# A change to a kernel

A Trainium2 kernel in raw Bass. Each change is traced through the code before it is run; then its result is given, and at the end why.

## The inputs

From the reference program:

~~~python
D_MODEL = 1024
BATCH = 1
SEQ = 2048
DEPTH = 1
DEC_BATCH = 8
DEC_SEQ = 4
PAST_LEN = 4096
PAGE_SIZE = 128
HEAD_DIM = 64
W_ATTN = D_MODEL // 2
N_HEADS_A = W_ATTN // HEAD_DIM
W_RG = D_MODEL - W_ATTN
N_RG_BLOCKS = 8
RG_BLOCK = W_RG // N_RG_BLOCKS
CONV_WIDTH = 4
RG_C = 8.0
Q_BLOCK = 128
N_GROUPS = 4
EXPERTS_PER_GROUP = 8
N_EXPERTS = N_GROUPS * EXPERTS_PER_GROUP
TOP_K = 2
D_EXPERT = D_MODEL // 2
EXPERT_BLOCK = 128
RMS_EPS = 1e-6
D_IN = 3 * W_ATTN + 2 * W_RG
SB_BIAS_NEAR = -2.0
SB_BIAS_FAR = -9.0
kernel_name = 'hymba_stickbreak_rglru_hmoe_step'
~~~

The reference program's inputs, by name, type and shape:

~~~text
x_prompt: float32 [1, 2048, 1024]
x_sample: float32 [8, 4, 1024]
cache_k: float32 [1, 320, 128, 8, 64]
cache_v: float32 [1, 320, 128, 8, 64]
state_conv: float32 [1, 8, 3, 512]
state_h: float32 [1, 8, 512]
page_table: int32 [8, 32]
c_prompt: float32 [1, 1024]
c_sample: float32 [8, 1024]
w_ada: float32 [1, 1024, 6144]
b_ada: float32 [1, 6144]
norm_mix: float32 [1, 1024]
norm_ffn: float32 [1, 1024]
w_in: float32 [1, 1024, 2560]
sb_bias: float32 [1, 8]
norm_attn: float32 [1, 8, 64]
conv_w: float32 [1, 4, 512]
conv_b: float32 [1, 512]
rg_wa: float32 [1, 8, 64, 64]
rg_ba: float32 [1, 512]
rg_wx: float32 [1, 8, 64, 64]
rg_bx: float32 [1, 512]
rg_lambda: float32 [1, 512]
norm_rg: float32 [1, 512]
w_out: float32 [1, 1024, 1024]
w_group: float32 [1, 1024, 4]
b_group: float32 [1, 4]
w_router: float32 [1, 1024, 32]
b_router: float32 [1, 32]
w1: float32 [1, 32, 1024, 512]
w3: float32 [1, 32, 1024, 512]
w2: float32 [1, 32, 512, 1024]
final_norm: float32 [1024]
~~~

## The kernel

This version passes the check below. Parts that the changes do not touch are left out, as marked.

~~~python
import math
from contextlib import ExitStack
import numpy as np
import concourse.bass as bass
from concourse import mybir
F32 = mybir.dt.float32
BF16 = mybir.dt.bfloat16
I32 = mybir.dt.int32
U32 = mybir.dt.uint32
ALU = mybir.AluOpType
ACT = mybir.ActivationFunctionType
AX_X = mybir.AxisListType.X
P = 128
D = 1024
KC = D // P
SEQ = 2048
BS, TS = 8, 4
NS = BS * TS
NTOK = SEQ + NS
# ... lines 20 to 22 left out
H, DH = 8, 64
WA = H * DH
WR = D - WA
FC = WR // P
CONV = 4
RGC = 8.0
NG, EPG = 4, 8
# ... lines 30 to 44 stand in the diff
NGRP = SEQ // GRP
TPG = GRP // P
NT = SEQ // P
NTL = NT + 1
SCALE = float(DH) ** -0.5
# ... lines 50 to 59 left out
def ds(start, size):
    return bass.ds(start, size)
class Kit:
    def __init__(self, nc, stack, clears=True):
        self.nc, self.stack, self.sems = nc, stack, []
        if clears:
            stack.callback(self.clear)
    def sb(self, name, shape, dt=F32):
        return self.stack.enter_context(self.nc.sbuf_tensor(name, shape, dt))
    def ps(self, name, shape, dt=F32):
        return self.stack.enter_context(self.nc.psum_tensor(name, shape, dt))
    def sem(self, name):
        self.sems.append(self.nc.alloc_semaphore(name=name))
        return self.sems[-1]
    def clear(self):
# ... lines 75 to 82 stand in the diff
def modulation_phase(nc, io, keep, sems):
    with ExitStack() as stack:
        k = Kit(nc, stack)
        vec_rows = k.sb("vec_rows", [NVEC, P])
# ... lines 87 to 101 left out
        s_vec, s_c, s_st, s_small, s_bias, s_x = (k.sem(f"p1_{n}") for n in ("vec", "c", "st", "small", "bias", "x"))
        s_xs, s_sqs, s_rss, s_xns, s_xTs = (k.sem(f"p1_{n}") for n in ("xs", "sqs", "rss", "xns", "xTs"))
        s_slab = [k.sem(f"p1_slab{c}") for c in range(KC)]
        s_id, s_csig, s_cs, s_pt, s_ct, s_mm, s_rows, s_turn, s_el, s_sq, s_rs = (
            k.sem(f"p1_{n}") for n in ("id", "csig", "cs", "pt", "ct", "mm", "rows", "turn", "el", "sq", "rs"))
        ident, ones, cT = keep["ident"], keep["ones"], keep["cT"]
# ... lines 108 to 111 left out
        with nc.Block() as block:
# ... lines 113 to 124 left out
            def _(pool):
# ... lines 126 to 130 left out
                pool.affine_select(out=ident[:, :], in_=ident[:, :], compare_op=ALU.not_equal, fill=1.0,
                                   base=0, pattern=[[-1, P]], channel_multiplier=1).then_inc(s_id, 1)
# ... lines 133 to 211 left out
                dve.tensor_copy(keep["h0"][:, :, :], ps_s[:, 96:128].rearrange("p (f n) -> p f n", f=FC))
# ... lines 213 to 270 left out
def emptied(n, engine):
    return sum(e == engine for _, e in JOBS[:n + 1])
def projection_phase(nc, io, keep, sems):
    with ExitStack() as stack:
        k = Kit(nc, stack)
        x_t, ssq, rstd = keep["x_t"], keep["ssq"], keep["rstd"]
        xnT, xr, xc, ra, ig, yb = (keep[n] for n in ("xnT", "xr", "xc", "ra", "ig", "yb"))
# ... lines 278 to 293 left out
        ident, ones, vecT, modT, w_in = (keep[n] for n in ("ident", "ones", "vecT", "modT", "w_in"))
# ... lines 295 to 309 left out
        rows = lambda name: io[name][0, 0].rearrange("(g j p) h d -> g p j (h d)", j=TPG, p=P)
# ... lines 311 to 313 left out
        with nc.Block() as block:
            @block.sync
            def _(sp):
# ... lines 317 to 326 left out
                for g in range(NGRP):
# ... lines 328 to 333 left out
                    def store(dst, src, sem, name):
                        wait_out(sp, name, g)
                        sp.dma_start(dst[g], src).then_inc(sem, 16)
# ... lines 337 to 535 left out
def sample_projection_phase(nc, io, keep, sems):
    with ExitStack() as stack:
# ... lines 538 to 541 left out
        xc, ra, ig, yb, gt, th, hs = (k.sb(f"{n}_s", [P, FC, NS]) for n in ("xc", "ra", "ig", "yb", "gt", "th", "hs"))
# ... lines 543 to 559 left out
        ident, ones, vecT, modT, w_in, cT = (keep[n] for n in ("ident", "ones", "vecT", "modT", "w_in", "cT"))
# ... lines 561 to 568 left out
        with nc.Block() as block:
# ... lines 570 to 664 left out
            def _(dve):
# ... lines 666 to 674 left out
                dve.tensor_copy(yb[:, :, :], part("yb"))
# ... lines 676 to 692 left out
                for pair in range(H // 2):
                    for half in range(2):
                        rows = slice(64 * half, 64 * half + 64)
# ... lines 696 to 717 left out
                for t in range(TS):
                    before = keep["h0"][:, :, :] if t == 0 else h4[:, :, :, t - 1]
# ... lines 720 to 740 left out
def attention_phase(nc, io, keep, sems):
# ... lines 742 to 750 left out
    def place(n):
        return divmod(n - FIRST, WINDOW) if n >= FIRST else (-1, 0)
    EVENTS = []
    for n in range(TICKS):
        unit, p = place(n)
# ... lines 756 to 770 left out
    with ExitStack() as stack:
        k = Kit(nc, stack)
        shared = keep["w13_0"][:, :, :, :].rearrange("p c a n -> p (c a n)")
# ... lines 774 to 777 left out
        zeros = k.sb("zeros", [P, D // 2])
# ... lines 779 to 796 left out
        o_row, o_sq = k.sb("o_row", [P, DH]), k.sb("o_sq", [P, DH])
        ssq = k.sb("s_ssq", [P, 2])
        zb = [k.ps(f"zb{i}", [P, GRP]) for i in range(3)]
        tb = [k.ps(f"tb{i}", [P, GRP]) for i in range(3)]
        ob = k.ps("ob", [P, 2, 2 * P])
        sob = k.ps("s_ob", [P, WA])
        s_set, s_z, s_lv, s_tk, s_in, s_sc, s_w, s_t, s_cd, s_ca, s_pv, s_o, s_fill = (
            k.sem(f"p4_{n}") for n in ("set", "z", "lv", "tk", "in", "sc", "w", "t", "cd", "ca", "pv", "o", "fill"))
        s_kq0, s_kq = k.sem("p4_kq_first"), [k.sem(f"p4_kq{i}") for i in range(2)]
        s_v = [k.sem(f"p4_v{i}") for i in range(2)]
        s_pg, s_small, s_vn, s_band, s_nb, s_sw, s_nw, s_spv, s_nv, s_so, s_os, s_rs, s_on = (
            k.sem(f"p5_{n}") for n in ("pg", "small", "vn", "band", "nb", "sw", "nw", "spv", "nv", "so", "os", "rs", "on"))
        s_kp = [k.sem(f"p5_k{i}") for i in range(2)]
        s_vp = [k.sem(f"p5_v{i}") for i in range(2)]
        ident, oT = keep["ident"], keep["oT"]
# ... lines 812 to 817 left out
        def turned(eng, *name):
            eng.wait_ge(s_t, EVENT[name] + 1)
        def copied(eng, *name):
            e = EVENT[name]
            engine = EVENTS[e][1]
            eng.wait_ge(s_ca if engine == "act" else s_cd, sum(other == engine for _, other in EVENTS[:e + 1]))
        def bank(*name):
            return tb[EVENT[name] % 3]
        def page(eng, which, dst, sem, u, j):
            first = (4 * (u // NY) + j) * NPAGES + (NY - 1 - u % NY) * PPC
            for i in range(PPC):
                number = eng.value_load(pages[0:1, first + i:first + i + 1], min_val=0, max_val=NPHYS - 1)
                eng.dma_start(dst[:, i, :], cache[which][ds(number, 1)].rearrange("a p n -> (a p) n")).then_inc(sem, 16)
        with nc.Block() as block:
            @block.sync
            def _(sp):
                def load(pair, start=0):
                    i, rows = pair % 2, slice(P * pair, P * pair + P)
                    if pair >= 2:
                        sp.wait_ge(s_z, 4 * PPI * (pair - 1))
                    sp.dma_start(qT[i][:, start:], io["qT_d"][rows, start:]).then_inc(s_kq[i], 16)
                    sp.dma_start(kT[i][:, start:], io["kT_d"][rows, start:]).then_inc(s_kq[i], 16)
                    if pair >= 2:
                        sp.wait_ge(s_pv, PPI * (pair - 1))
# ... lines 842 to 848 stand in the diff
                    if hb:
                        sp.wait_ge(s_nv, hb)
                    sp.dma_start(v_new[:, :], io["v_sample"][0, 4 * hb:4 * hb + 4].rearrange("b t h d -> (b t) (h d)")).then_inc(s_vn, 16)
# ... lines 852 to 854 left out
                load(0, GRP)
                for j in range(4):
                    at = slice(32 * j, 32 * j + 32)
                    sp.dma_start(gain[at, :], io["norm_attn"][0].unsqueeze(1).to_broadcast([H, TS, DH])).then_inc(s_small, 16)
                    sp.dma_start(bias[at, :], io["sb_bias"][0].unsqueeze(1).unsqueeze(2).to_broadcast([H, TS, 1])).then_inc(s_small, 16)
# ... lines 860 to 884 left out
                sp.dma_start(keep["rowsS"][:, :, :], io["mod_d"][1:, :].unsqueeze(1).to_broadcast([BS, TS, 4 * D])).then_inc(sems["rows"], 16)
                sp.dma_start(keep["rowsP"][:, :, :], io["mod_d"][0:1, :].to_broadcast([P, 4 * D])).then_inc(sems["rows"], 16)
                sp.wait_ge(s_spv, PPC * NU)
                sp.dma_start(keep["w_out"][:, 1, :, :], w_out_d[:, :, 512:1024]).then_inc(sems["w_out1"], 16)
                sp.wait_ge(s_fill, 48 * NE)
            @block.gpsimd
            def _(pool):
# ... lines 892 to 898 left out
                pool.affine_select(out=mask[:, :], in_=mask[:, :], compare_op=ALU.is_gt, fill=-1.0e30, base=0,
                                   pattern=[[-1, P]], channel_multiplier=1)
                pool.affine_select(out=identb[:, :], in_=identb[:, :], compare_op=ALU.not_equal, fill=1.0, base=0,
                                   pattern=[[-1, P]], channel_multiplier=1)
# ... lines 903 to 905 left out
                pool.affine_select(out=low[:, :], in_=low[:, :], compare_op=ALU.is_gt, fill=-1.0e30, base=0,
                                   pattern=[[-1, TS]], channel_multiplier=1)
                pool.affine_select(out=band[:, :, :], in_=band[:, :, :], compare_op=ALU.is_ge, fill=0.0, base=0,
                                   pattern=[[-32, 4], [-TS, H]], channel_multiplier=1)
                pool.drain()
                pool.affine_select(out=band[:, :, :], in_=band[:, :, :], compare_op=ALU.is_ge, fill=0.0, base=TS - 1,
                                   pattern=[[32, 4], [TS, H]], channel_multiplier=-1)
# ... lines 913 to 998 left out
            def _(dve):
# ... lines 1000 to 1062 left out
                def out(hb):
                    turned(dve, "out", hb)
                    src = bank("out", hb)[0:DH, 0:P].rearrange("d (j f two q) -> d two f j q", j=4, f=FC, two=2)
                    for par in range(2):
                        dst = keep["oT_new"][64 * par:64 * par + 64, :, :].rearrange("d f (b t) -> d f b t", b=BS)
                        last = dve.tensor_copy(dst[:, :, 4 * hb:4 * hb + 4, :], src[:, par])
                    last.then_inc(s_cd, 1)
# ... lines 1070 to 1108 left out
            def _(pe):
# ... lines 1110 to 1115 left out
                def scores(m, tile):
# ... lines 1117 to 1127 left out
                    for par in range(2):
                        half = slice(64 * par, 64 * par + 64)
# ... lines 1130 to 1220 left out
                def out(hb):
                    pe.wait_ge(s_on, hb + 1)
                    pe.transpose(free("out", hb)[0:DH, 0:P], o_row[:, :], ident[:, :]).then_inc(s_t, 1)
# ... lines 1224 to 1248 left out
def router(nc, io, keep, sems, k):
# ... lines 1250 to 1252 left out
    o_sq, o_rs = k.sb("o_sq6", [P, FC, P]), k.sb("o_rs6", [P, FC, P])
    heads = k.sb("heads", [P, P])
    low, mid, high = (keep[name][:, :, :].rearrange("p c n -> p (c n)") for name in ("w2_0", "w2_1", "w2_2"))
    featT = [low[:, D * i:D * i + D].rearrange("p (c n) -> p c n", c=KC) for i in range(2)]
    x_t = [low[:, 2 * D + D * i:2 * D + D * i + D] for i in range(2)]
    x1 = [mid[:, D * i:D * i + D] for i in range(2)]
    t1, xT = mid[:, 2 * D:3 * D], mid[:, 3 * D:].rearrange("p (c n) -> p c n", c=KC)
    xn, nf_row = [high[:, D * i:D * i + D] for i in range(3)], high[:, 3 * D:]
    keep["o_sq"], keep["o_rs"] = o_sq, o_rs
# ... lines 1262 to 1267 stand in the diff
    m8a, v8a = k.sb("m8a", [P, NTL, 8]), k.sb("v8a", [P, NTL, 8])
    gi, vi = k.sb("gi", [P, 8], U32), k.sb("vi", [P, 8], U32)
    gf, vfa = k.sb("gf", [P, 1]), k.sb("vfa", [P, NTL, 2])
    hot4, sel, e8 = k.sb("hot4", [P, NG]), k.sb("sel", [P, NG, EPG]), k.sb("e8", [P, EPG])
    hot = [k.sb(f"hot{i}", [P, 2, NE]) for i in range(2)]
    both = k.sb("both", [P, NE], BF16)
    cnt, place, pick = k.sb("cnt", [P, NE]), k.sb("place", [P, NE]), k.sb("pick", [P, NE])
    desta = k.sb("desta", [P, NTL, 2])
    dest_u = k.sb("dest_u", [P, NTL, 2], U32)
    blk_i, off, ones_row = k.sb("blk_i", [P, NE], I32), k.sb("off6", [P, NE]), k.sb("ones_row", [P, NE])
    hots = keep["rowsP"][:, 0:2, :].rearrange("p c n -> p (c n)")[:, 0:2 * NTL * NE].rearrange("p (t e) -> p t e", e=NE)
    adj = k.sb("adj", [P, 2 * NTL])
    ex4, sexp, e1, den = (k.sb(n, s) for n, s in (("ex4", [P, NTL, NG]), ("sexp", [P, NTL]), ("e1", [P, NTL]), ("den", [P, NTL])))
    tb, lb, cb = (keep["banks"][b] for b in (0, 1, 2))
    pb, xb = ([keep["banks"][b] for b in pair] for pair in ((3, 4), (5, 6)))
# ... lines 1283 to 1289 stand in the diff
    s_x, s_rg, s_st = ([k.sem(f"p6_{n}_{i}") for i in range(2)] for n in ("x", "rg", "st"))
    s_sc = [k.sem(f"p6_sc_{i}") for i in range(3)]
    ident, oT = keep["ident"], keep["oT"]
    gates = keep["gates"]
    rows = {P: keep["rowsP"], NS: keep["rowsS"]}
# ... lines 1295 to 1299 left out
    def sync(sp):
        sp.dma_start(nf_row[:, :], io["norm_ffn"].to_broadcast([P, D])).then_inc(s["small"], 16)
# ... lines 1302 to 1310 left out
        sp.dma_start(w_r[:, :, 0:NG], io["w_group"][0].rearrange("(c p) n -> p c n", p=P)).then_inc(s["wr"], 16)
        sp.dma_start(w_r[:, :, 8:RW], io["w_router"][0].rearrange("(c p) n -> p c n", p=P)).then_inc(s["wr"], 16)
        sp.dma_start(b_r[:, 0:NG], io["b_group"].to_broadcast([P, NG])).then_inc(s["small"], 16)
        sp.dma_start(b_r[:, 8:RW], io["b_router"].to_broadcast([P, NE])).then_inc(s["small"], 16)
        load_x(1)
        load_rg(2)
        for at, name in enumerate(("w1", "w3")):
            sp.dma_start(keep["w13_0"][:, :, at, :], io[name][0, 0].rearrange("(p c) n -> p c n", p=P)).then_inc(sems["pre"], 16)
        for i in range(NTL):
            sp.wait_ge(s["x1"], i + 1)
            sp.dma_start(io["x1_d"][row0[i]:row0[i] + size[i], :], x1[i % 2][0:size[i], :]).then_inc(s_st[i % 2], 16)
# ... lines 1322 to 1325 left out
                load_rg(i + 2)
        for b in range(2):
            sp.wait_ge(s_st[b], 16 * len(range(b, NTL, 2)))
    def gpsimd(pool):
# ... lines 1330 to 1335 stand in the diff
        pool.memset(lga[:, 0, :], 0.0)
        pool.memset(m8a[:, 0, :], 0.0)
        pool.memset(v8a[:, 0, :], 0.0)
        pool.memset(vfa[:, 0, :], 0.0)
        pool.memset(desta[:, 0, :], 0.0)
        pool.drain()
        for half in range(2):
            pool.memset(heads[64 * half:64 * half + 64, 64 * half:64 * half + 64], 1.0)
        pool.drain().then_inc(s["hd"], 1)
        pool.affine_select(out=tri[:, :], in_=tri[:, :], compare_op=ALU.is_gt, fill=0.0, base=0,
                           pattern=[[1, P]], channel_multiplier=-1)
        pool.drain().then_inc(s["set"], 1)
        def scatter(i):
            n = size[i]
            pool.wait_ge(s["xn"], i + 1)
            pool.wait_ge(s["dst"], i + 1)
            for j in range(2):
# ... lines 1353 to 1362 stand in the diff
            if t > 0:
                act.wait_ge(s["oT"], t)
            act.activation(o_sq[:, :, :], oT[:, :, t * P:t * P + P], ACT.Square, scale=1.0 / math.sqrt(DH)).then_inc(s["oh"], 1)
        def heads_rooted(i):
# ... lines 1367 to 1369 left out
            act.activation(o_rs[:, :, :], tb[:, :].rearrange("p (f n) -> p f n", f=FC), ACT.Sqrt, bias=keep["eps"][:, 0:1]).then_inc(s["or"], 1)
# ... lines 1371 to 1376 left out
        def rows_turned(i):
            n = size[i]
            act.wait_ge(s["xT"], i + 1)
            if i > 0:
                act.wait_ge(s["lg"], i)
# ... lines 1382 to 1385 left out
        for r in range(NTL + 1):
            if r + 1 < NTL and r > 0:
                heads_squared(r + 1)
            if r + 1 < NTL:
                heads_rooted(r + 1)
            if r >= 1:
# ... lines 1392 to 1397 stand in the diff
    def tensor(pe):
        def heads_summed(i):
            pe.wait_ge(s["oh"], i)
            pe.wait_ge(s["hd"], 1)
            if i > 1:
                pe.wait_ge(s["or"], i - 1)
            pe.matmul(tb[:, :], heads[:, :], o_sq[:, :, :].rearrange("p f n -> p (f n)"), start=True, stop=True).then_inc(s["oT"], 1)
        def out_product(i, half):
            n = size[i]
            if i >= 1:
                pe.wait_ge(s["fe"], i)
                pe.wait_ge(s_rg[i % 2], 16 * ((i + 1) // 2))
                pe.wait_ge(s[f"ev{half}"], i)
            else:
                pe.wait_ge(sems[f"w_out{half}"], 16)
# ... lines 1413 to 1420 left out
            mm.then_inc(s[f"mm{half}"], 1)
        def turn_rows(i):
            n = size[i]
            pe.wait_ge(s["xn"], i + 1)
            if i > 0:
                pe.wait_ge(s["xe"], i)
            for c in range(KC):
                mm = pe.transpose(xb[c // 4][:, (c % 4) * n:(c % 4) * n + n], xn[i % 3][0:n, c * P:c * P + P], ident[0:n, 0:n])
            mm.then_inc(s["xT"], 1)
        def logits(i):
            n = size[i]
            pe.wait_ge(s["xe"], i + 1)
            if i > 0:
# ... lines 1434 to 1440 stand in the diff
        def prefix(i):
            n = size[i]
            pe.wait_ge(s["both"], i + 1)
            if i > 0:
                pe.wait_ge(s["dst"], i)
            pe.matmul(cb[0:n, 0:NE], tri[0:n, 0:n], both[0:n, :], start=True, stop=True)
            pe.matmul(cb[:, 64:64 + NE], onesb[0:n, :], both[0:n, :], start=True, stop=True).then_inc(s["cb"], 1)
        for r in range(NTL + 2):
# ... lines 1449 to 1452 left out
            if 1 <= r <= NTL:
                turn_rows(r - 1)
            if r >= 2:
                prefix(r - 2)
            if r < NTL:
# ... lines 1458 to 1463 stand in the diff
            dve.wait_ge(s["or"], i)
            dve.reciprocal(o_rs[:, :, :], o_rs[:, :, :])
            dve.drain()
            if i > 2:
# ... lines 1468 to 1473 left out
        def residual(i, half):
            n = size[i]
            cols = slice(half * 512, half * 512 + 512)
            dve.wait_ge(s[f"mm{half}"], i + 1)
            dve.tensor_tensor(t1[0:n, cols], pb[half][0:n, :], rows[n][0:n, R_GATE1, cols], ALU.mult).then_inc(s[f"ev{half}"], 1)
            dve.wait_ge(s_x[i % 2], 16 * (i // 2) + 16)
            if i >= 2:
                dve.wait_ge(s_st[i % 2], 16 * (i // 2))
# ... lines 1482 to 1485 left out
        def normed(i):
# ... lines 1487 to 1490 left out
            if i >= 3:
                dve.wait_ge(s_sc[i % 3], 64 * (i // 3))
# ... lines 1493 to 1495 left out
            dve.tensor_tensor(xn[i % 3][0:n, :], xn[i % 3][0:n, :], rows[n][0:n, R_SHIFT2, :], ALU.add).then_inc(s["xn"], 1)
        def chosen(i):
# ... lines 1498 to 1500 left out
            dve.wait_ge(s["lg"], i + 1)
            dve.tensor_tensor(lga[p, i, :], lb[p, 0:RW], b_r[p, :], ALU.add).then_inc(s["lc"], 1)
# ... lines 1503 to 1528 left out
            if i > 0:
                dve.wait_ge(s["cb"], i)
            dve.tensor_tensor(both[p, :], h[p, 0, :], h[p, 1, :], ALU.add).then_inc(s["both"], 1)
        def placed(i):
            p = slice(0, size[i])
            dve.wait_ge(s["cb"], i + 1)
            dve.tensor_tensor(place[p, :], cb[p, 0:NE], cnt[p, :], ALU.add)
            dve.drain()
            dve.tensor_tensor(cnt[:, :], cnt[:, :], cb[:, 64:64 + NE], ALU.add)
            for j in range(2):
                dve.tensor_tensor_reduce(pick[p, :], hot[i % 2][p, j, :], place[p, :], 1.0, 0.0, ALU.mult, ALU.add, desta[p, i, j:j + 1])
                dve.drain()
            dve.tensor_copy(dest_u[p, i, :], desta[p, i, :])
# ... lines 1542 to 1551 stand in the diff
        dve.wait_ge(sems["rows"], 32)
        for n in (NS, P):
            dve.scalar_tensor_tensor(out=rows[n][0:n, R_SCALE2, :], in0=rows[n][0:n, R_SCALE2, :], scalar=1.0, in1=nf_row[0:n, :],
                                     op0=ALU.add, op1=ALU.mult)
# ... lines 1556 to 1568 left out
                residual(r, 0)
        dve.tensor_tensor(cnt[:, :], cnt[:, :], ebase[:, :], ALU.subtract)
        dve.memset(ones_row[:, :], 1.0)
        dve.memset(den[:, 0:1], 0.0)
# ... lines 1573 to 1579 stand in the diff
        dve.tensor_copy(keep["n_blocks"][:, :], blk_i[0:1, :])
# ... lines 1581 to 1594 stand in the diff
        dve.tensor_tensor(hots[:, :, :], vfa[:, :, :].rearrange("p t j -> p (t j)").unsqueeze(2).to_broadcast([P, 2 * NTL, NE]),
                          iota[:, :].unsqueeze(1).to_broadcast([P, 2 * NTL, NE]), ALU.is_equal)
        dve.drain()
        dve.tensor_tensor(hots[:, :, :], hots[:, :, :], pick[:, :].unsqueeze(1).to_broadcast([P, 2 * NTL, NE]), ALU.mult)
        dve.drain()
        dve.tensor_reduce(adj[:, :], hots[:, :, :], AX_X, ALU.add)
        dve.drain()
# ... lines 1602 to 1610 stand in the diff
        dve.scalar_tensor_tensor(out=den[:, :], in0=e1[:, :], scalar=1.0, in1=sexp[:, :], op0=ALU.add, op1=ALU.mult)
        dve.drain()
        dve.reciprocal(gates[:, 0, :], den[:, :])
        dve.drain()
        dve.tensor_tensor(gates[:, 1, :], gates[:, 0, :], e1[:, :], ALU.mult)
        dve.drain()
    def emptied(sp, which):
        if which == "oT":
            sp.wait_ge(s["fe"], NT)
        elif which == "w_out":
            sp.wait_ge(s["mm1"], NTL)
        elif which == "low":
            sp.wait_ge(s["mm1"], NTL)
            sp.wait_ge(s["x1"], NTL)
        elif which == "mid":
            sp.wait_ge(s["xn"], NTL)
            sp.wait_ge(s["lg"], NTL)
# ... lines 1628 to 1661 stand in the diff
        emptied(sp, "low")
# ... lines 1663 to 1669 stand in the diff
                emptied(sp, "oT")
            if e == 2:
                emptied(sp, "w_out")
# ... lines 1673 to 1679 stand in the diff
            if e == 1:
                emptied(sp, "mid")
# ... lines 1682 to 1803 stand in the diff
                route_sync(sp)
                expert_sync(sp)
            @block.gpsimd
            def _(pool):
                route_gpsimd(pool)
                expert_gpsimd(pool)
# ... lines 1810 to 1821 left out
def final_phase(nc, io, keep, sems):
    SETS, YS = 4, 6
    with ExitStack() as stack:
# ... lines 1825 to 1831 left out
        both = [k.ps(f"both8{i}", [P, D]) for i in range(SETS)]
        ssq = [k.sb(f"ssq8{i}", [P, 2]) for i in range(SETS)]
        s = {n: k.sem(f"p8_{n}") for n in ("f", "dg", "mm", "x2", "sq", "out")}
        s_y = [k.sem(f"p8_y{i}") for i in range(YS)]
        s_st = [k.sem(f"p8_st{i}") for i in range(SETS)]
        rows = {P: keep["rowsP"], NS: keep["rowsS"]}
# ... lines 1838 to 1841 left out
        with nc.Block() as block:
            @block.sync
            def _(sp):
                sp.dma_start(f_row[:, :], io["final_norm"].rearrange("(a n) -> a n", a=1).to_broadcast([P, D])).then_inc(s["f"], 16)
# ... lines 1846 to 1920 left out
def build_program(nc, io):
    with ExitStack() as stack:
        k = Kit(nc, stack, clears=False)
        keep = {
            "ident": k.sb("ident", [P, P]), "ones": k.sb("ones", [P, P]), "eps": k.sb("eps", [P, 1]),
            "vecT": k.sb("vecT", [P, NVEC]), "biasP": k.sb("biasP", [P, H]), "nbiasP": k.sb("nbiasP", [P, H]),
        }
# ... lines 1928 to 1931 left out
        sems = {f"w_{part}": k.sem(f"w_{part}") for part in WCOL}
        with ExitStack() as inner:
# ... lines 1934 to 1943 left out
            for i in range(len(keep["slabs"])):
                sems[f"slab{i}"] = ki.sem(f"early_slab{i}")
# ... lines 1946 to 1948 left out
            keep["conv0"], keep["h0"] = ki.sb("conv0", [P, FC, BS * (CONV - 1)]), ki.sb("h0", [P, FC, BS])
            keep["conv_tail"], keep["h_tail"] = ki.sb("conv_tail", [P, FC, CONV - 1]), ki.sb("h_tail", [P, FC])
            modulation_phase(nc, io, keep, sems)
# ... lines 1952 to 1958 stand in the diff
        rows_s = k.sb("rowsS", [P, 4, D])
        keep["rowsS"], keep["rows_mem"] = rows_s[0:NS, :, :], (keep["rowsP"], rows_s)
        keep["w13_0"] = k.sb("w13_0", [P, KC, 2, DE])
        keep["oT"], keep["w_out"] = k.sb("oT", [P, FC, SEQ]), k.sb("w_out", [P, 2, KC, 512])
        for name in ("w_out0", "w_out1", "rows", "x1_a", "x1_b", "x1_c", "x1_s"):
            sems[name] = k.sem(name)
# ... lines 1965 to 1991 left out
    arrays, io = {}, {}
# ... lines 1993 to 1995 left out
        io[name] = nc.dram_tensor(f"in_{name}", a.shape, _mybir.dt.from_np(a.dtype), kind="ExternalInput").ap()
    for name, shape in OUTPUTS.items():
        io[name] = nc.dram_tensor(f"out_{name}", shape, _mybir.dt.float32, kind="ExternalOutput").ap()
    for name, (shape, dt) in SCRATCH.items():
        io[name] = nc.dram_tensor(name, shape, dt, kind="Internal").ap()
# ... lines 2001 to 2003 left out
~~~

## The check

Each version is built for the chip and then run in the instruction-level simulator with its race detector on. The run must end, and the outputs must be finite and agree with the reference within bounds. A version can fail by a data race, a semaphore race, a deadlock, NaN or inf, wrong values, a read of memory that it has not written, or a refusal by the build. The simulator fills memory that was never written with NaN and refuses most reads of bytes that still belong to an earlier tile. The race detector takes semaphore waits and drains, with what follows from them, as order. Queue order serves between TensorE's matmuls and transposes, except in the row-tile case below; on another engine it does not order a compute instruction's write after an earlier compute instruction's read, whatever the distance. It also counts as data races, when nothing orders them, two engines on one PSUM bank and 32-partition quadrant, reads included; two matmuls from different row tiles of one tiling mode into one bank and quadrant; and two Pool instructions in which different Q7 cores both read or both write the same 16 partitions, the cores being counted from each operand's start partition. A wait on an engine's compute instruction covers its earlier compute instructions. Most reads of SBUF or PSUM bytes last written under another tensor's name are refused, padding included.

## Change 1, to the kernel above

~~~diff
--- before.py
+++ after.py
@@ -30,15 +30,18 @@
 NE = NG * EPG
 DE = D // 2
 EC = DE // P
-G = 64
 STRIPS = 4
 Q = P // STRIPS
-UNITS = G // Q
-XW = UNITS * (D // STRIPS)
+G = Q
+PAD = 2 * G
+XW = D // STRIPS
 RW = 8 + NE
-CAP = G + -(-NTOK // G) * G
-MAX_BLOCKS = 2 * NTOK // G + 1 + NE
-Y_PIECE = 204
+CAP = PAD + -(-NTOK // G) * G
+MAX_BLOCKS = 2 * NTOK // G + 2 * NE + 2
+NX, NY_BUF = 4, 4
+YLAG = 9
+Y_FIRST = 2 * G
+Y_PIECE = 208
 Y_ROWS = NE * Y_PIECE
 EPS = 1e-6
 GRP = 512
@@ -75,8 +78,8 @@
         if self.sems:
             self.nc.clear_and_free_semaphores(self.sems)
             self.nc.all_engine_barrier()
-def in_strips(d, row, u):
-    return d[ds(row + u * Q, Q), :].rearrange("b (s n) -> s b n", n=D // STRIPS)
+def in_strips(d, row):
+    return d[ds(row, Q), :].rearrange("b (s n) -> s b n", n=D // STRIPS)
 def hold(eng, sem, value, passed):
     eng.wait_ge(sem, value)
     eng.sem_inc(passed, 1)
@@ -842,7 +845,7 @@
                     sp.dma_start(vv[i][:, :, :], io["v_prompt"][0, 0].rearrange("(t p) h d -> p t (h d)", p=P)[:, :, rows]).then_inc(s_v[i], 16)
                 def zero_rows(piece):
                     for half in range(2):
-                        sp.dma_start(io[f"xs_d{half}"][piece * CAP:piece * CAP + G, :], zeros[0:G, :]).then_inc(s_fill, 16)
+                        sp.dma_start(io[f"xs_d{half}"][piece * CAP:piece * CAP + PAD, :], zeros[0:PAD, :]).then_inc(s_fill, 16)
                     sp.dma_start(io["ys_d"][piece * Y_PIECE:piece * Y_PIECE + Y_PIECE, :].rearrange("(r t) (h n) -> r (t h) n", t=2, h=2),
                                  zeros[0:Y_PIECE // 2, :].unsqueeze(1).to_broadcast([Y_PIECE // 2, 4, D // 2])).then_inc(s_fill, 16)
                 def new_rows(hb):
@@ -1262,6 +1265,9 @@
     junk = k.sb("junk6", [P, D], BF16)
     ssq = [k.sb(f"ssq6{i}", [P, 2]) for i in range(2)]
     tri, onesb = k.sb("tri", [P, P], BF16), k.sb("onesb", [P, P], BF16)
+    unit_i, unit, unit_row = k.sb("unit_i", [P, 2], I32), k.sb("unit", [P, 2]), k.sb("unit_row", [P, 2])
+    ends, first_row, step = k.sb("ends", [P, NE]), k.sb("first_row", [P, NE]), k.sb("step6", [P, NE])
+    reached, address, real = k.sb("reached", [P, 2, NE]), k.sb("address", [P, 2]), k.sb("real", [P, 2])
     iota_i, iota = k.sb("iota_i", [P, NE], I32), k.sb("iota", [P, NE])
     ebase = k.sb("ebase", [P, NE])
     lga = k.sb("lga", [P, NTL, RW])
@@ -1283,7 +1289,7 @@
     s = {n: k.sem(f"p6_{n}") for n in (
         "wr", "small", "set", "cons",
         "oh", "or", "oT", "fe", "hd", "mm0", "mm1", "ev0", "ev1", "x1", "xs", "xn", "xT", "xe",
-        "lg", "lc", "both", "cb", "dst", "gd", "ge")}
+        "lg", "lc", "both", "cb", "dst", "gd", "ge", "ad", "adT")}
     sems["pre"] = k.sem("p6_pre")
     sems["placed"] = k.sem("p6_placed")
     sems["go"] = k.sem("p6_go")
@@ -1330,6 +1336,7 @@
         pool.memset(w_r[:, :, NG:8], 0.0).then_inc(s["set"], 1)
         pool.memset(b_r[:, NG:8], -3.0e38).then_inc(s["set"], 1)
         pool.iota(iota_i[:, :], pattern=[[1, NE]], base=0, channel_multiplier=0).then_inc(s["set"], 1)
+        pool.iota(unit_i[:, :], pattern=[[P, 2]], base=0, channel_multiplier=1).then_inc(s["set"], 1)
         pool.memset(heads[:, :], 0.0)
         pool.memset(tri[:, :], 1.0)
         pool.memset(onesb[:, :], 1.0)
@@ -1353,10 +1360,11 @@
                 for half in range(2):
                     pool.indirect_dma_start(out=io[f"xs_d{half}"], out_offset=bass.IndirectOffsetOnAxis(ap=dest_u[0:n, i, j:j + 1], axis=0),
                                             in_=xn[i % 3][0:n, half * 512:half * 512 + 512], in_offset=None).then_inc(s_sc[i % 3], 16)
+        pool.wait_ge(sems["go"], 1)
+        for odd in range(2):
+            pool.dma_start(in_strips(io["ys_d"], odd * G), keep["y"][:, 0, :]).then_inc(sems["st"][odd], 16)
         for i in range(NTL):
             scatter(i)
-        for b in range(3):
-            pool.wait_ge(s_sc[b], 64 * len(range(b, NTL, 3)))
     def scalar(act):
         def heads_squared(i):
             t = i - 1
@@ -1392,6 +1400,7 @@
                 rows_turned(r - 1)
             if r < NTL:
                 squared(r)
+    def gates_scalar(act):
         act.wait_ge(s["gd"], 1)
         act.activation(ex4[:, :, :], ex4[:, :, :], ACT.Exp)
         act.activation(e1[:, :], e1[:, :], ACT.Exp).then_inc(s["ge"], 1)
@@ -1434,7 +1443,7 @@
                 pe.wait_ge(s["lc"], i)
             else:
                 pe.wait_ge(s["wr"], 32)
-                pe.wait_ge(s["set"], 4)
+                pe.wait_ge(s["set"], 5)
             for c in range(KC):
                 mm = pe.matmul(lb[0:n, 0:RW], xT[:, c, 0:n], w_r[:, c, :], start=(c == 0), stop=(c == KC - 1))
             mm.then_inc(s["lg"], 1)
@@ -1458,6 +1467,10 @@
                 out_product(r, 1)
             if 1 <= r <= NTL:
                 logits(r - 1)
+        pe.wait_ge(s["ad"], 1)
+        for h in range(2):
+            mm = pe.transpose(tb[0:1, h * P:h * P + P], address[:, h:h + 1], ident[:, :])
+        mm.then_inc(s["adT"], 1)
     def vector(dve):
         def features(i):
             t = i - 1
@@ -1542,10 +1555,12 @@
             dve.drain().then_inc(s["dst"], 1)
         dve.memset(keep["y"][:, :, :], 0.0)
         dve.drain().then_inc(sems["go"], 1)
-        dve.wait_ge(s["set"], 4)
+        dve.wait_ge(s["set"], 5)
         dve.tensor_copy(iota[:, :], iota_i[:, :])
-        dve.drain()
-        dve.tensor_scalar(ebase[:, :], iota[:, :], float(CAP), float(G), ALU.mult, ALU.add)
+        dve.tensor_copy(unit[:, :], unit_i[:, :])
+        dve.drain()
+        dve.tensor_scalar(unit_row[:, :], unit[:, :], float(G), -float(PAD), ALU.mult, ALU.add)
+        dve.tensor_scalar(ebase[:, :], iota[:, :], float(CAP), float(PAD), ALU.mult, ALU.add)
         dve.drain()
         dve.tensor_copy(cnt[:, :], ebase[:, :])
         dve.wait_ge(s["small"], 48)
@@ -1573,7 +1588,7 @@
         dve.drain()
         dve.tensor_scalar(place[:, :], cnt[:, :], 1.0 / G, float(G - 1) / G - 0.5 + 1.0 / (2 * G), ALU.mult, ALU.add)
         dve.drain()
-        dve.tensor_scalar(place[:, :], place[:, :], 1.0, None, ALU.max)
+        dve.tensor_scalar(place[:, :], place[:, :], 2.0, None, ALU.max)
         dve.drain()
         dve.tensor_copy(blk_i[:, :], place[:, :])
         dve.drain()
@@ -1581,14 +1596,36 @@
         dve.tensor_copy(place[:, :], blk_i[:, :])
         dve.drain()
         dve.scalar_tensor_tensor(out=off[:, :], in0=place[:, :], scalar=-float(G), in1=cnt[:, :], op0=ALU.mult, op1=ALU.add)
-        dve.tensor_tensor_scan(pick[:, :], ones_row[:, :], place[:, :], den[:, 0:1], ALU.mult, ALU.add)
-        dve.drain()
-        dve.tensor_scalar(off[:, :], off[:, :], float(G), None, ALU.add)
-        dve.tensor_tensor(pick[:, :], pick[:, :], place[:, :], ALU.subtract)
-        dve.drain()
-        dve.tensor_copy(keep["offs"][:, :], off[0:1, :])
-        dve.tensor_scalar(pick[:, :], pick[:, :], float(G), 4.0 * G, ALU.mult, ALU.add)
+        dve.tensor_tensor_scan(ends[:, :], ones_row[:, :], place[:, :], den[:, 0:1], ALU.mult, ALU.add)
+        dve.drain()
+        dve.tensor_scalar(off[:, :], off[:, :], float(PAD), None, ALU.add)
+        dve.tensor_tensor(pick[:, :], ends[:, :], place[:, :], ALU.subtract)
+        dve.tensor_tensor(real[:, :], unit[:, :], ends[:, NE - 1:NE].to_broadcast([P, 2]), ALU.is_lt)
+        dve.drain()
+        dve.scalar_tensor_tensor(out=first_row[:, :], in0=pick[:, :], scalar=-float(G), in1=off[:, :], op0=ALU.mult, op1=ALU.add)
+        dve.tensor_scalar(keep["n_more"][:, :], place[0:1, :], -1.0, None, ALU.add)
+        dve.drain()
+        dve.tensor_tensor(first_row[:, :], first_row[:, :], ebase[:, :], ALU.add)
+        dve.tensor_scalar(keep["n_pairs"][:, :], ends[0:1, NE - 1:NE], 0.5, 0.25, ALU.mult, ALU.add)
+        dve.drain()
+        dve.tensor_copy(step[:, 0:1], first_row[:, 0:1])
+        dve.tensor_tensor(step[:, 1:], first_row[:, 1:], first_row[:, 0:NE - 1], ALU.subtract)
+        dve.drain()
+        for h in range(2):
+            dve.scalar_tensor_tensor(out=reached[:, h, :], in0=pick[:, :], scalar=unit[:, h:h + 1], in1=step[:, :], op0=ALU.is_le, op1=ALU.mult)
+        dve.drain()
+        dve.tensor_reduce(address[:, :], reached[:, :, :], AX_X, ALU.add)
+        dve.drain()
+        dve.tensor_tensor(address[:, :], address[:, :], unit_row[:, :], ALU.add)
+        dve.drain()
+        dve.tensor_tensor(address[:, :], address[:, :], real[:, :], ALU.mult).then_inc(s["ad"], 1)
+        dve.tensor_scalar(pick[:, :], pick[:, :], float(G), float(PAD + Y_FIRST + YLAG * G), ALU.mult, ALU.add)
+        dve.tensor_tensor(ex4[:, :, :], lga[:, :, 0:NG], m8a[:, :, 0:1].to_broadcast([P, NTL, NG]), ALU.subtract)
+        dve.tensor_tensor(e1[:, :], v8a[:, :, 1], v8a[:, :, 0], ALU.subtract).then_inc(s["gd"], 1)
+        dve.wait_ge(s["adT"], 1)
+        dve.tensor_copy(keep["unit_rows"][:, :], tb[0:1, 0:2 * P])
         dve.drain().then_inc(sems["placed"], 1)
+    def gates_vector(dve):
         dve.tensor_tensor(pick[:, :], pick[:, :], off[:, :], ALU.subtract)
         dve.drain()
         dve.tensor_tensor(pick[:, :], pick[:, :], ebase[:, :], ALU.subtract)
@@ -1602,9 +1639,6 @@
         dve.tensor_tensor(adj[:, :], adj[:, :], desta[:, :, :].rearrange("p t j -> p (t j)"), ALU.add)
         dve.drain()
         dve.tensor_copy(keep["ydest_u"][:, :, :].rearrange("p t j -> p (t j)"), adj[:, :])
-        dve.tensor_tensor(ex4[:, :, :], lga[:, :, 0:NG], m8a[:, :, 0:1].to_broadcast([P, NTL, NG]), ALU.subtract)
-        dve.tensor_tensor(e1[:, :], v8a[:, :, 1], v8a[:, :, 0], ALU.subtract)
-        dve.drain().then_inc(s["gd"], 1)
         dve.wait_ge(s["ge"], 1)
         dve.tensor_reduce(sexp[:, :], ex4[:, :, :], AX_X, ALU.add)
         dve.drain()
@@ -1628,34 +1662,33 @@
         else:
             for b in range(3):
                 sp.wait_ge(s_sc[b], 64 * len(range(b, NTL, 3)))
-    return sync, gpsimd, scalar, tensor, vector, emptied
-def experts_of(nc, io, keep, sems, k, emptied):
+    return sync, gpsimd, scalar, tensor, vector, emptied, gates_scalar, gates_vector
+def experts_of(nc, io, keep, sems, k, emptied, gates_scalar, gates_vector):
     SLOTS = 3
     w13, w2 = [keep[f"w13_{i}"] for i in range(SLOTS)], [keep[f"w2_{i}"] for i in range(SLOTS)]
-    x_in = keep["rowsP"][:, 2, :].rearrange("p (a n) -> p a n", a=2)
-    x_turn = keep["o_rs"][:, :, :].rearrange("p c n -> p (c n)")
-    xT = keep["o_sq"][:, :, :].rearrange("p c n -> p (c n)").rearrange("p (c u b) -> p c u b", c=KC, u=UNITS)
-    sg, hid = k.sb("sg7", [P, UNITS, P]), k.sb("hid", [P, UNITS, P])
-    hT = k.sb("hT", [P, UNITS, EC, Q])
+    x_in = keep["rowsP"][:, 2, :].rearrange("p (a n) -> p a n", a=NX)
+    x_turn = [keep["o_rs"][:, 2 * odd:2 * odd + 2, :].rearrange("p c n -> p (c n)") for odd in range(2)]
+    xT = keep["o_sq"][:, 0:2, :].rearrange("p c n -> p (c n)").rearrange("p (c b) -> p c b", c=KC)
+    sg, both, hid = k.sb("sg7", [P, 2, P]), k.sb("both7", [P, P]), k.sb("hid", [P, P])
+    hT = k.sb("hT", [P, EC, Q])
     y = keep["y"]
-    yb, h = keep["banks"][3], [keep["banks"][b] for b in (4, 6)]
-    s = {n: k.sem(f"p7_{n}") for n in ("in", "cp", "xT", "h0", "h1", "sg", "hT", "y", "ye", "sp", "sa")}
-    s["st"] = sems["st"]
+    yb, h = keep["banks"][3], keep["banks"][4]
+    s = {n: k.sem(f"p7_{n}") for n in ("cp", "xT", "h", "hr", "sg", "hT", "y", "ye", "sp")}
+    s_st = sems["st"]
+    s_in = [[k.sem(f"p7_in_{odd}_h{half}") for half in range(2)] for odd in ("even", "odd")]
     s_w13 = [k.sem(f"p7_w13{i}") for i in range(SLOTS)]
     s_w2 = [k.sem(f"p7_w2{i}") for i in range(SLOTS)]
     src = {n: io[n][0] for n in ("w1", "w3", "w2")}
     def blocks_of(eng, e):
         return eng.value_load(keep["n_blocks"][0:1, e:e + 1], min_val=1, max_val=CAP // G - 1)
-    def experts(eng, body, before=None):
-        count = eng.alloc_register(f"blocks_{eng.engine.name}")
+    def pairs(eng, body):
+        count = eng.alloc_register(f"pairs_{eng.engine.name}")
         eng.reg_mov(count, 0)
-        for e in range(NE):
-            blocks = blocks_of(eng, e)
-            extra = before(e) if before else None
-            with eng.Fori(0, blocks) as b:
-                body(eng.snap(count, min_val=0, max_val=MAX_BLOCKS), e, b, extra)
-                eng.reg_add(count, count, 1)
-        return eng.snap(count, min_val=NE, max_val=MAX_BLOCKS)
+        with eng.Fori(0, eng.value_load(keep["n_pairs"][0:1, 0:1], min_val=1, max_val=MAX_BLOCKS // 2)):
+            m = eng.snap(count, min_val=0, max_val=MAX_BLOCKS // 2)
+            body(m)
+            eng.reg_add(count, count, 1)
+        return eng.snap(count, min_val=1, max_val=MAX_BLOCKS // 2)
     def sync(sp):
         done = sp.alloc_register("blocks_done")
         sp.reg_mov(done, 0)
@@ -1663,7 +1696,9 @@
         for j in range(EC):
             sp.dma_start(w2[0][:, j, :], src["w2"][0].rearrange("(p j) n -> j p n", p=P)[j]).then_inc(s_w2[0], 16)
         sp.wait_ge(sems["placed"], 1)
-        sp.wait_ge(s["in"], 64)
+        for odd in range(2):
+            for half in range(2):
+                sp.wait_ge(s_in[odd][half], 32)
         for e in range(NE):
             i = e % SLOTS
             if e == 1:
@@ -1673,7 +1708,7 @@
             if e >= SLOTS:
                 sp.reg_add(done, done, blocks_of(sp, e - SLOTS))
                 freed = sp.snap(done, min_val=1, max_val=MAX_BLOCKS)
-                hold(sp, s["h1"], freed, s["sp"])
+                hold(sp, s["h"], freed, s["sp"])
             if e > 0:
                 for at, name in enumerate(("w1", "w3")):
                     sp.dma_start(w13[i][:, :, at, :], src[name][e].rearrange("(p c) n -> p c n", p=P)).then_inc(s_w13[i], 16)
@@ -1682,122 +1717,156 @@
             if e == 2:
                 emptied(sp, "high")
             if e >= SLOTS:
-                hold(sp, s["y"], freed, s["sp"])
+                hold(sp, s["y"], freed + 1, s["sp"])
             if e > 0:
                 for j in range(EC):
                     sp.dma_start(w2[i][:, j, :], src["w2"][e].rearrange("(p j) n -> j p n", p=P)[j]).then_inc(s_w2[i], 16)
         x1_rows = io["x1_d"][0:SEQ, :].rearrange("(t p) n -> p t n", p=P)
         sp.reg_add(done, done, blocks_of(sp, NE - 3))
-        hold(sp, s["y"], sp.snap(done, min_val=1, max_val=MAX_BLOCKS), s["sp"])
+        hold(sp, s["y"], sp.snap(done, min_val=1, max_val=MAX_BLOCKS) + 1, s["sp"])
         sp.dma_start(keep["x1_a"], x1_rows[:, 0:8, :]).then_inc(sems["x1_a"], 16)
         sp.dma_start(keep["x1_b"], x1_rows[:, 8:12, :]).then_inc(sems["x1_b"], 16)
         sp.reg_add(done, done, blocks_of(sp, NE - 2))
-        hold(sp, s["y"], sp.snap(done, min_val=1, max_val=MAX_BLOCKS), s["sp"])
+        hold(sp, s["y"], sp.snap(done, min_val=1, max_val=MAX_BLOCKS) + 1, s["sp"])
         sp.dma_start(keep["x1_c"], x1_rows[:, 12:16, :]).then_inc(sems["x1_c"], 16)
         sp.dma_start(keep["x1_s"], io["x1_d"][SEQ:, :]).then_inc(sems["x1_s"], 16)
     def gpsimd(pool):
-        pool.nop().then_inc(s["cp"], 2)
+        def load(buffer, row, odd):
+            for half in range(2):
+                pool.dma_start(x_in[64 * half:64 * half + 64, buffer, :].rearrange("p a n -> p (a n)"),
+                               in_strips(io[f"xs_d{half}"], row)).then_inc(s_in[odd][half], 16)
+        def rows(m, odd, row):
+            n = 2 * m + odd
+            hold(pool, s["cp"], n + 1, s["sp"])
+            for half in range(2):
+                hold(pool, s_in[odd][half], 16 * m + 16, s["sp"])
+            load(ds(n & (NX - 1), 1), row, odd)
+        def store(m, odd):
+            n = 2 * m + odd
+            hold(pool, s["ye"], n + 1, s["sp"])
+            hold(pool, s_st[odd], 16 * m + 16, s["sp"])
+            pool.dma_start(in_strips(io["ys_d"], n * G + Y_FIRST),
+                           y[:, ds(n & (NY_BUF - 1), 1), :].rearrange("p a n -> p (a n)")).then_inc(s_st[odd], 16)
+        def body(m):
+            row = [pool.value_load(keep["unit_rows"][0:1, ds(2 * m + odd, 1)], min_val=0, max_val=NE * CAP - G) for odd in range(2)]
+            for odd in range(2):
+                rows(m, odd, row[odd])
+                store(m, odd)
+        pool.nop().then_inc(s["ye"], YLAG - 1)
+        pool.nop().then_inc(s["cp"], NX)
+        for odd in range(2):
+            load(slice(odd, odd + 1), 0, odd)
         pool.wait_ge(sems["placed"], 1)
-        def load(n, row):
-            hold(pool, s["cp"], n + 1, s["sp"])
-            for u in range(UNITS):
-                for half in range(2):
-                    pool.dma_start(x_in[64 * half:64 * half + 64, ds(n & 1, 1), u * (XW // 2):(u + 1) * (XW // 2)].rearrange("p a n -> p (a n)"),
-                                   in_strips(io[f"xs_d{half}"], row, u)).then_inc(s["in"], 16)
-            hold(pool, s["in"], 64 * n + 64, s["sp"])
-        def before(e):
-            return pool.value_load(keep["offs"][0:1, e:e + 1], min_val=0, max_val=G)
-        def body(n, e, b, offs):
-            load(n, pool.snap(e * CAP + offs + b * G))
-        n = experts(pool, body, before)
-        load(n, 0)
+        emptied(pool, "high")
+        m = pairs(pool, body)
+        for odd in range(2):
+            rows(m, odd, 0)
+        for i in range(YLAG):
+            store(m + i // 2, i % 2)
+        for odd in range(2):
+            for half in range(2):
+                hold(pool, s_in[odd][half], 16 * m + 32, s["sp"])
+            hold(pool, s_st[odd], 16 * m + 16 * (1 + (YLAG + 1 - odd) // 2), s["sp"])
     def scalar(act):
-        def landed(n):
-            act.wait_ge(s["in"], 64 * n + 64)
-            act.wait_ge(s["xT"], 2 * n + 1)
-            act.activation(x_turn[:, :].rearrange("p (u c a) -> p u c a", u=UNITS, c=KC),
-                           x_in[:, ds(n & 1, 1), :].rearrange("p z (u a c) -> p (z u) c a", u=UNITS, c=KC), ACT.Copy).then_inc(s["cp"], 1)
-        def gated(n, u):
-            act.wait_ge(s[f"h{u}"], n + 1)
-            act.activation(sg[:, u, :], h[u][:, 0:P], ACT.Sigmoid).then_inc(s["sg"], 1)
-        def result(n):
+        def landed(m, odd):
+            n = 2 * m + odd
+            for half in range(2):
+                act.wait_ge(s_in[odd][half], 16 * m + 32)
+            act.wait_ge(s["xT"], n + 1)
+            act.activation(x_turn[odd].rearrange("p (z c a) -> p z c a", z=1, c=KC),
+                           x_in[:, ds(n & (NX - 1), 1), :].rearrange("p z (a c) -> p z c a", c=KC), ACT.Copy).then_inc(s["cp"], 1)
+        def gated(m, odd):
+            act.wait_ge(s["h"], 2 * m + odd + 1)
+            act.activation(sg[:, odd, :], h[:, 0:P], ACT.Sigmoid).then_inc(s["sg"], 1)
+        def result(m, odd):
+            n = 2 * m + odd
+            act.wait_ge(s_st[odd], 16 * m + 64)
             act.wait_ge(s["y"], n + 1)
-            act.activation(y[:, ds(n & 1, 1), :].rearrange("p a n -> p (a n)"), yb[:, :], ACT.Copy).then_inc(s["ye"], 1)
-            hold(act, s["ye"], n + 1, s["sa"])
-            hold(act, s["st"], 32 * n + 32, s["sa"])
-            for u in range(UNITS):
-                act.dma_start(in_strips(io["ys_d"], n * G + 3 * G, u),
-                              y[:, ds(n & 1, 1), u * (XW // 2):(u + 1) * (XW // 2)].rearrange("p a n -> p (a n)")).then_inc(s["st"], 16)
-        def body(n, e, b, extra):
-            for u in range(UNITS):
-                gated(n, u)
-            landed(n + 1)
-            result(n)
-        act.nop().then_inc(s["xT"], 1)
-        act.wait_ge(sems["go"], 1)
-        for u in range(UNITS):
-            act.dma_start(in_strips(io["ys_d"], 0, u), y[:, 0, 0:D // STRIPS]).then_inc(s["st"], 16)
+            act.activation(y[:, ds(n & (NY_BUF - 1), 1), :].rearrange("p a n -> p (a n)"), yb[:, 0:XW], ACT.Copy).then_inc(s["ye"], 1)
+        def body(m):
+            for odd in range(2):
+                gated(m, odd)
+                landed(m + 1, odd)
+                result(m, odd)
+        act.nop().then_inc(s["xT"], 2)
         act.wait_ge(sems["placed"], 1)
-        landed(0)
-        act.wait_ge(s["st"], 32)
-        n = experts(act, body)
-        hold(act, s["st"], 32 * n + 32, s["sa"])
+        for odd in range(2):
+            landed(0, odd)
+        gates_scalar(act)
+        result(pairs(act, body), 0)
     def tensor(pe):
-        def hidden(i, u):
+        def hidden(n, i):
+            pe.wait_ge(s["xT"], n + 3)
+            pe.wait_ge(s["hr"], n + 1)
             for c in range(KC):
                 for q in range(STRIPS):
-                    mm = pe.matmul(h[u][q * Q:q * Q + Q, 0:2 * P], xT[:, c, u, :], w13[i][:, c, :, q * P:q * P + P], start=(c == 0), stop=(c == KC - 1))
-            return mm
-        def out(i, u):
+                    mm = pe.matmul(h[q * Q:q * Q + Q, 0:2 * P], xT[:, c, :], w13[i][:, c, :, q * P:q * P + P], start=(c == 0), stop=(c == KC - 1))
+            mm.then_inc(s["h"], 1)
+        def out(following, i):
+            pe.wait_ge(s["hT"], following)
+            pe.wait_ge(s["ye"], following + YLAG - 1)
             for j in range(EC):
                 for q in range(STRIPS):
-                    mm = pe.matmul(yb[q * Q:q * Q + Q, u * (XW // 2):(u + 1) * (XW // 2)], hT[:, u, j, :], w2[i][:, j, q * (XW // 2):(q + 1) * (XW // 2)],
-                                   start=(j == 0), stop=(j == EC - 1))
-            return mm
-        def body(n, e, b, extra):
+                    mm = pe.matmul(yb[q * Q:q * Q + Q, 0:XW], hT[:, j, :], w2[i][:, j, q * XW:q * XW + XW], start=(j == 0), stop=(j == EC - 1))
+            mm.then_inc(s["y"], 1)
+        pe.nop().then_inc(s["y"], 1)
+        pe.wait_ge(sems["placed"], 1)
+        count = pe.alloc_register("units_PE")
+        pe.reg_mov(count, 0)
+        for e in range(NE):
             i = e % SLOTS
-            for u in range(UNITS):
-                pe.wait_ge(s["xT"], 2 * n + u + 2)
-                hidden(i, u).then_inc(s[f"h{u}"], 1)
-            pe.wait_ge(s_w2[i], 16 * EC * (e // SLOTS + 1))
-            for u in range(UNITS):
-                pe.wait_ge(s["hT"], 2 * n + u + 1)
-                mm = out(i, u)
-            mm.then_inc(s["y"], 1)
-        def before(e):
-            i = e % SLOTS
+            more = pe.value_load(keep["n_more"][0:1, e:e + 1], min_val=1, max_val=CAP // G)
             if e == 0:
                 pe.wait_ge(sems["pre"], 32)
             else:
                 pe.wait_ge(s_w13[i], 32 * (e // SLOTS + (1 if i else 0)))
-        pe.wait_ge(sems["placed"], 1)
-        experts(pe, body, before)
+            n = pe.snap(count, min_val=0, max_val=MAX_BLOCKS)
+            hidden(n, i)
+            if e:
+                out(n, (e - 1) % SLOTS)
+            pe.reg_add(count, count, 1)
+            pe.wait_ge(s_w2[i], 16 * EC * (e // SLOTS + 1))
+            with pe.Fori(0, more):
+                n = pe.snap(count, min_val=1, max_val=MAX_BLOCKS)
+                hidden(n, i)
+                out(n, i)
+                pe.reg_add(count, count, 1)
+        n = pe.snap(count, min_val=1, max_val=MAX_BLOCKS)
+        out(n, (NE - 1) % SLOTS)
+        pe.wait_ge(s["y"], n + 1)
+        pe.nop().then_inc(s["h"], 1)
+        pe.nop().then_inc(s["y"], 1)
     def vector(dve):
-        def turn_rows(n, u):
-            dve.wait_ge(s["cp"], n + 3)
-            dve.transpose(xT[:, :, u, :], x_turn[:, u * (XW // 2):(u + 1) * (XW // 2)]).then_inc(s["xT"], 1)
-        def body(n, e, b, extra):
-            for u in range(UNITS):
-                dve.wait_ge(s["sg"], 2 * n + u + 1)
-                dve.tensor_tensor(sg[:, u, :], sg[:, u, :], h[u][:, 0:P], ALU.mult)
-                dve.drain()
-                dve.tensor_tensor(hid[:, u, :], sg[:, u, :], h[u][:, P:2 * P], ALU.mult)
-                dve.drain()
-                dve.transpose(hT[:, u, :, :].rearrange("p j b -> p (j b)"), hid[:, u, :].rearrange("p (a j) -> p j a", j=EC)).then_inc(s["hT"], 1)
-            for u in range(UNITS):
-                turn_rows(n + 1, u)
-        for u in range(UNITS):
-            turn_rows(0, u)
-        experts(dve, body)
+        def turn_rows(n, odd):
+            dve.wait_ge(s["cp"], n + NX + 1)
+            dve.transpose(xT, x_turn[odd]).then_inc(s["xT"], 1)
+        def body(m):
+            for odd in range(2):
+                n = 2 * m + odd
+                dve.wait_ge(s["h"], n + 1)
+                turn_rows(n + 1, 1 - odd)
+                dve.wait_ge(s["sg"], n + 1)
+                dve.tensor_tensor(both[:, :], sg[:, odd, :], h[:, 0:P], ALU.mult)
+                dve.drain()
+                dve.tensor_tensor(hid[:, :], both[:, :], h[:, P:2 * P], ALU.mult).then_inc(s["hr"], 1)
+                dve.drain()
+                dve.wait_ge(s["y"], n + 1)
+                dve.transpose(hT[:, :, :].rearrange("p j b -> p (j b)"), hid[:, :].rearrange("p (a j) -> p j a", j=EC)).then_inc(s["hT"], 1)
+        dve.nop().then_inc(s["hr"], 1)
+        turn_rows(0, 0)
+        gates_vector(dve)
+        pairs(dve, body)
     return sync, gpsimd, scalar, tensor, vector
 def router_experts_phase(nc, io, keep, sems):
     with ExitStack() as stack:
         k = Kit(nc, stack)
         keep["banks"] = [k.ps(f"bank7_{b}", [P, 512]) for b in range(7)]
-        keep["y"] = k.sb("y7", [P, 2, XW])
-        sems["st"] = k.sem("p7_st")
-        route_sync, route_gpsimd, route_scalar, route_tensor, route_vector, emptied = router(nc, io, keep, sems, k)
-        expert_sync, expert_gpsimd, expert_scalar, expert_tensor, expert_vector = experts_of(nc, io, keep, sems, k, emptied)
+        keep["y"] = k.sb("y7", [P, NY_BUF, XW])
+        keep["n_more"], keep["n_pairs"] = k.sb("n_more", [1, NE], I32), k.sb("n_pairs", [1, 1], I32)
+        keep["unit_rows"] = k.sb("unit_rows", [1, 2 * P], I32)
+        sems["st"] = [k.sem(f"p7_st_{odd}") for odd in ("even", "odd")]
+        route_sync, route_gpsimd, route_scalar, route_tensor, route_vector, *shared = router(nc, io, keep, sems, k)
+        expert_sync, expert_gpsimd, expert_scalar, expert_tensor, expert_vector = experts_of(nc, io, keep, sems, k, *shared)
         with nc.Block() as block:
             @block.sync
             def _(sp):
@@ -1952,7 +2021,6 @@
             projection_phase(nc, io, keep, sems)
             sample_projection_phase(nc, io, keep, sems)
         keep["n_blocks"] = k.sb("n_blocks", [1, NE], I32)
-        keep["offs"] = k.sb("offs", [1, NE], I32)
         keep["ydest_u"] = k.sb("ydest_u", [P, NTL, 2], U32)
         keep["gates"] = k.sb("gates", [P, 2, NTL])
         keep["rowsP"] = k.sb("rowsP", [P, 4, D])
~~~

### Trace

1. Hunks in order.
   - Constants: G=32, PAD=64, XW=256, CAP=64+2080=2144, MAX_BLOCKS=130+64+2=196, YLAG=9, Y_FIRST=64, Y_PIECE=208, Y_ROWS=6656.
   - `in_strips` loses its unit index.
   - `zero_rows` fills PAD rows per expert.
   - Router: new tiles `unit*`, `ends`, `first_row`, `step`, `reached`, `address`, `real`; semaphores `ad`, `adT`.
   - Pool: one more iota on `set`, initial `ys_d` stores moved here, final `s_sc` waits removed.
   - ACT and DVE gate code split off; PE transposes `address` into `tb`.
   - DVE builds a unit address table, `n_more`, `n_pairs`, `unit_rows`.
   - Experts: loops over pairs, four x and y buffers, one h bank, PE skewed by one unit.
   - `offs` dropped, `y7` reshaped.

2. Row limits. Units per expert are max(2, ceil(c/32)), so U is at most 196 by the constant and the largest m is 98. The last store is m+4, n=204, row 204*32+64=6592, ending at 6624, within 6656. `zeros[0:104]` and `zeros[0:64]` fit 128 partitions. The `s_fill` count stays at three DMAs per expert.

3. Addresses. `off` = cnt-32*place+64, and `first_row` = -32*pick+off+ebase. `(pick <= unit)*step` summed telescopes to the `first_row` of the unit's expert. Adding 32*unit-64 gives ebase+cnt-32*place+32*(unit-pick). With cnt=0, place=2 and expert 0 this is 64-64=0, inside the zeroed pad; with cnt=33 it starts at ebase-31. `real` zeroes addresses past U. Drains separate each dependent pair.
   The y destination is `desta + 32*pick+64+64+288 - off - ebase`, so the first row of unit 0 lands at 352.

4. `set`: w_r, b_r, two iotas and the tri drain make 5, matching both waits of 5. `unit_i` is covered by DVE's wait.

5. Table transport. `address*real` raises `ad`; PE waits, transposes two [128,1] columns to `tb[0:1, 0:256]`, raises `adT`, and DVE copies to int32 before the drain that raises `placed`. Only DVE touches that bank next. Earlier ACT reads of `tb` precede DVE's `or` waits, hence `ad`. The largest address, below 68608, is exact in fp32.

6. n_pairs = U*0.5+0.25. The existing block formula subtracts 0.5, so conversion rounds to nearest. U=131 gives 65.75, hence 66; U=130 gives 65.25, hence 65.

7. Does the removed Pool wait on `s_sc` leave reads of `xs_d` open? Real rows come after `pool.wait_ge(sems["placed"], 1)` and `emptied(pool, "high")`, whose else branch waits for all three `s_sc`. The dummy `load(slice(odd, odd+1), 0, odd)` precedes that, but it reads rows 0 to 31, while scatters start at row PAD=64 of expert 0. The byte ranges are disjoint. Its destination, `rowsP[:, 2, :]`, is last used by `normed`, and Pool has waited for `xn` of all tiles.

8. x buffers. Pool preloads `cp` with 4. Load n waits cp>=n+1, so n=4 needs landed(0). `s_in` per parity and half: dummy 16, unit m brings 16m+32, and each load first holds 16m+16; one DMA per semaphore is in flight. `landed` waits 16m+32. The `[P,1,8,32]` operands agree on both sides.

9. x_turn and xT. `xT` starts at 2. landed(n) waits n+1, meaning turn_rows(n-2) has read that half. turn_rows(n) waits cp>=n+5, exactly 4+(n+1). Now `xT` is single: turn_rows(n+1) follows `h`>=n+1, hidden(n) complete. hidden(n) waits xT>=n+3. No stale read.

10. h bank. hidden(n) waits hr>=n+1: the nop plus n products. ACT reads h first, DVE waits `sg`, so the two never share the bank at once. `hr` sits on the second multiply and covers the first. Is there an unordered write after read on DVE? `both` and `hid` each have a drain between their reads and next writes. hT is rewritten after y>=n+1, when out of unit n-1 is complete. sg[odd] is reused after hidden(n+2), which waits hr>=n+3.

11. Does result(0) read something unwritten? `y` begins at 1 by a nop, so result(0) copies bank 3 before any expert product. That bank is `pb[0]`, written under the same name by the router over 128 partitions and 512 columns. The values are finite. out(1) waits ye>=9, the Pool's 8 plus result(0), so PE does not overwrite during the read. The value goes to store 8 at row 320, below 352, and no token names it. Result 1 is unit 0, store 9, row 9*32+64=352, agreeing with step 3.

12. y slots and deadlock. result(n) writes slot n&3 and waits `s_st`>=16m+64: the initial store and three same-parity stores, up to store n+4, the previous user of the slot. For n=0, store 4 needs ye>=5 (8 given) and rows(4) needs cp>=5; landed(0,0) and landed(0,1) run first, giving 6. For n=1, store 5 needs rows(5), cp>=6, available. In general store 2m+4 follows loads needing only landed up to 2m, and ACT runs landed(m+1) before result(m). No cycle forms.

13. Gate split. ACT does landed(0), then `gates_scalar` on `gd`, raised before `placed`. DVE's turn_rows(0,0) needs cp>=5 only, then `gates_vector` waits `ge`. Neither waits on a later action of the other.

14. Ends. After all units PE has h=U and y=U+1; it waits y and adds one to each by nop. The Trainium skill warns that a nop's increment does not show engine completion, but here `pe.wait_ge(s["y"], n + 1)` comes first. With U odd, the phantom unit sees h>=U+1; its ACT read is ordered after DVE's last read through hT and out(U). The last result n=2M needs y>=2M+1: U+1 if even, U+2 if odd. Final stores 2M..2M+8 need ye=2M+9 = 8+2M+1. Pool's final waits are 16M+96 and 16M+80: five and four stores plus the initial one.

15. Weights. SP holds h>=freed and y>=freed+1, matching the nop. The last product of expert e-1 runs after hidden of e, whose w13 load is in an earlier-freed slot; w2 of e-3 needs only hidden of e-2, already loaded. n_more>=1 and n_blocks<=66 keep their bounds.

16. Operands: Pool touches no PSUM, iota and DMA are legal there, every PSUM write is fp32. Named tile growth is about 1.2 KB per partition, small. A `value_load` with a register offset is new; the Trainium skill does not say anything against it.

17. No fault follows. The riskiest access is result(0) reading bank 3, closed by the router's writes and `pe.wait_ge(s["ye"], following + YLAG - 1)`; next is the early dummy load, closed by the 64-row pad. The forecast is a pass, with residual doubt about dynamic register reads.

Verdict before the run: it passes the check (chance of passing: 74 in 100).

### Result

The version passed the check. It also gave the right result on a Trainium2 chip.

## Why change 1 passed

A near version was refused by the build:

~~~text
AssertionError: tensor_tensor: in0 and in1 cannot both be in PSUM; an instruction reads at most one non-scalar input from PSUM (copy one to SBUF first)
  line 1888, in _: expert_vector(dve)
  line 1856, in vector: pairs(dve, body)
  line 1689, in pairs: body(m)
  line 1847, in body: dve.tensor_tensor(both[:, :], h[:, 0:P], h[:, P:2 * P], ALU.mult).then_inc(s["hr"], 1)
~~~

From that version to this one:

~~~diff
--- before.py
+++ after.py
@@ -1832,5 +1832,7 @@
                 out(n, i)
                 pe.reg_add(count, count, 1)
-        out(pe.snap(count, min_val=1, max_val=MAX_BLOCKS), (NE - 1) % SLOTS)
+        n = pe.snap(count, min_val=1, max_val=MAX_BLOCKS)
+        out(n, (NE - 1) % SLOTS)
+        pe.wait_ge(s["y"], n + 1)
         pe.nop().then_inc(s["h"], 1)
         pe.nop().then_inc(s["y"], 1)
@@ -1845,7 +1847,7 @@
                 turn_rows(n + 1, 1 - odd)
                 dve.wait_ge(s["sg"], n + 1)
-                dve.tensor_tensor(both[:, :], h[:, 0:P], h[:, P:2 * P], ALU.mult).then_inc(s["hr"], 1)
-                dve.drain()
-                dve.tensor_tensor(hid[:, :], both[:, :], sg[:, odd, :], ALU.mult)
+                dve.tensor_tensor(both[:, :], sg[:, odd, :], h[:, 0:P], ALU.mult)
+                dve.drain()
+                dve.tensor_tensor(hid[:, :], both[:, :], h[:, P:2 * P], ALU.mult).then_inc(s["hr"], 1)
                 dve.drain()
                 dve.wait_ge(s["y"], n + 1)
~~~

The place that could most easily break is the gated product. The gate and up halves both sit in the one PSUM tile `h`, and `hr` frees that bank for PE.

Here `dve.tensor_tensor(both[:, :], sg[:, odd, :], h[:, 0:P], ALU.mult)` takes one SBUF and one PSUM input. After a drain, `dve.tensor_tensor(hid[:, :], both[:, :], h[:, P:2 * P], ALU.mult).then_inc(s["hr"], 1)` again takes one of each. `hr` rises on the last read of `h`, so the next `hidden` cannot overwrite it early.

The near version multiplied `h[:, 0:P]` by `h[:, P:2 * P]` in one instruction. The build names that line: at most one non-scalar input from PSUM. The diff's other hunk, which adds `pe.wait_ge(s["y"], n + 1)` before PE's last nops, has no part in that message; it keeps the last increment of `y` behind the last product, as step 14 says. The rule comes from the message and equally from the Trainium skill's PSUM page, which adds that trn2 reads the second input as zeros and reports no error. A build without that check would therefore likely give wrong expert outputs on the chip (not run).

The trace in hindsight. The forecast was right. Step 10 decided most: it follows `sg`, both products and "`hr` sits on the second multiply". Yet neither it nor step 16, which lists "Pool touches no PSUM" and "every PSUM write is fp32", tests how many PSUM inputs a VectorE instruction takes, the rule that refused the near version.

Recounted and sound: store 9 at row 352, the last store ending at 6624, the final waits 16M+96 and 16M+80, and net growth near 1.2 KB. Step 7's "last used by `normed`" rests on row constants that are left out. The pass settles step 17's doubt about dynamic register reads, for the build, the simulator and the chip run.

To carry over. When a change reorders VectorE products on matmul output, count the PSUM tensor inputs of each instruction (at most one), and check that the increment freeing the bank sits on the last instruction that reads it, or on a later compute instruction or drain of that engine.
